# A change to a kernel

A Trainium2 kernel in Tile for eight cores. Each change is traced through the code before it is run; then its result is given, and at the end why.

## The inputs

From the reference program:

~~~python
D_MODEL = 1024
BATCH = 1
SEQ = 512
DEPTH = 2
GRID_W = 64
HEAD_DIM = 64
EPS = 1e-6
NA_HEADS = 6
NA_WIN_H = 8
NA_WIN_W = 16
A_WIDTH = NA_HEADS * HEAD_DIM
MLA_HEADS = 6
MLA_Q_RANK = 256
MLA_KV_RANK = 128
MLA_NOPE = 64
MLA_ROPE = 32
MLA_QK = MLA_NOPE + MLA_ROPE
MLA_V = 64
B_WIDTH = MLA_HEADS * MLA_V
ROPE_THETA = 10000.0
Q_BLOCK = 128
CONV_GROUPS = 4
CONV_CH = CONV_GROUPS * HEAD_DIM
CONV_W = 3
C_WIDTH = CONV_CH
D_MIX = A_WIDTH + B_WIDTH + C_WIDTH
IN_SIZES = (A_WIDTH, A_WIDTH, A_WIDTH, MLA_Q_RANK, MLA_KV_RANK, MLA_ROPE, C_WIDTH, C_WIDTH, C_WIDTH)
IN_COLS = sum(IN_SIZES)
N_EXPERTS = 16
EXPERT_FF = 1024
CAPACITY_FACTOR = 2
kernel_name = 'hybrid_natten_mla_shortconv_ec_moe'
_drawn_inputs = setup_float32
def setup_float32(seed: int = 0) -> dict:
    key = jax.random.key(0)
    ks = jax.random.split(key, 22)
    f32 = jnp.float32
    def nrm(k, shape, scale):
        return jax.random.normal(k, shape, f32) * scale
    def gain(k, shape):
        return 1.0 + 0.05 * jax.random.normal(k, shape, f32)
    res_scale = (2 * DEPTH) ** -0.5
    return {
        'x': nrm(ks[0], (BATCH, SEQ, D_MODEL), 1.0),
        'norm_mix': gain(ks[1], (DEPTH, D_MODEL)),
        'w_in': nrm(ks[2], (DEPTH, D_MODEL, IN_COLS), D_MODEL ** -0.5),
        'q_norm_a': gain(ks[3], (DEPTH, HEAD_DIM)),
        'k_norm_a': gain(ks[4], (DEPTH, HEAD_DIM)),
        'rpb': nrm(ks[5], (DEPTH, NA_HEADS, 2 * NA_WIN_H - 1, 2 * NA_WIN_W - 1), 0.1),
        'cq_norm': gain(ks[6], (DEPTH, MLA_Q_RANK)),
        'w_uq': nrm(ks[7], (DEPTH, MLA_Q_RANK, MLA_HEADS * MLA_QK), MLA_Q_RANK ** -0.5),
        'ckv_norm': gain(ks[8], (DEPTH, MLA_KV_RANK)),
        'w_ukv': nrm(ks[9], (DEPTH, MLA_KV_RANK, MLA_HEADS * (MLA_NOPE + MLA_V)), MLA_KV_RANK ** -0.5),
        'q_norm_b': gain(ks[10], (DEPTH, MLA_QK)),
        'k_norm_b': gain(ks[11], (DEPTH, MLA_QK)),
        'conv_w': nrm(ks[12], (DEPTH, CONV_W, CONV_CH), CONV_W ** -0.5),
        'out_norm': gain(ks[13], (DEPTH, D_MIX)),
        'w_out': nrm(ks[14], (DEPTH, D_MIX, D_MODEL), D_MIX ** -0.5 * res_scale),
        'norm_ffn': gain(ks[15], (DEPTH, D_MODEL)),
        'w_router': nrm(ks[16], (DEPTH, D_MODEL, N_EXPERTS), D_MODEL ** -0.5),
        'b_router': nrm(ks[17], (DEPTH, N_EXPERTS), 0.01),
        'w_gate': nrm(ks[18], (DEPTH, N_EXPERTS, D_MODEL, EXPERT_FF), D_MODEL ** -0.5),
        'w_up': nrm(ks[19], (DEPTH, N_EXPERTS, D_MODEL, EXPERT_FF), D_MODEL ** -0.5),
        'w_down': nrm(ks[20], (DEPTH, N_EXPERTS, EXPERT_FF, D_MODEL), EXPERT_FF ** -0.5),
    }
def setup_float32(seed=0):
    import zlib
    import numpy as np
    out = dict(_drawn_inputs(seed))
    spreads = {}
    factors = {'b_router': 22.387}
    for name, (base, spread) in spreads.items():
        noise = np.random.default_rng([zlib.crc32(name.encode()), seed]).standard_normal(out[name].shape)
        drawn = base * np.exp(spread * noise) if base else spread * noise
        out[name] = jnp.asarray(drawn.astype(out[name].dtype))
    for name, factor in factors.items():
        out[name] = (out[name] * factor).astype(out[name].dtype)
    return out
def setup_inputs():
    return {k: jnp.asarray(v).astype(jnp.bfloat16) for k, v in setup_float32(0).items()}
~~~

## The kernel

This version passes the check below. Parts that the changes do not touch are left out, as marked.

~~~python
import ml_dtypes
import numpy as np
import concourse.bass as bass
from concourse import mybir
F32 = mybir.dt.float32
BF = mybir.dt.bfloat16
ALU = mybir.AluOpType
AF = mybir.ActivationFunctionType
AX = mybir.AxisListType
ALL = ("core_a", "core_b", "hbm")
GROUPS = [list(range(8))]
NEG = -30000.0
# ... lines 13 to 17 left out
def _consts():
# ... lines 19 to 21 left out
    ident = np.eye(128, dtype=np.float32)
    iota = np.broadcast_to(np.arange(64, dtype=np.float32), (128, 64))
    cl, r = lo // 8, lo % 8
    krsel = np.zeros((128, 64), np.float32)
    for i in range(32):
        krsel[i, i] = 1.0
# ... lines 28 to 35 left out
    BO = (hi[:, None] == hi[None, :]).astype(np.float32)
    I2 = (lo[:, None] == np.arange(64)[None, :]).astype(np.float32)
    R = np.arange(8)
# ... lines 39 to 46 left out
    T = np.arange(4)[None, :] * 128 + p[:, None]
# ... lines 48 to 57 left out
def bc(ap, n):
    return ap.unsqueeze(len(ap.shape)).to_broadcast(list(ap.shape) + [n])
def kernel(tc, ins, outs):
    nc = tc.nc
    V, A, G, SP = nc.vector, nc.scalar, nc.gpsimd, nc.sync
# ... lines 63 to 72 left out
    def dap(name, off, dims):
        return bass.AP(ins[name], off, dims)
    def sync_dep(a, b):
        tc.add_manual_dep(a.ins, b.ins.name, mybir.DependencyInfo(mybir.DependencyClass.Sync, mybir.DependencyReason.DATA), reason="pace")
    with tc.sbuf_pool(name="sb", bufs=1) as sb, tc.sbuf_pool(name="wk", bufs=2) as wk, tc.sbuf_pool(name="f2p", bufs=4) as f2p, tc.sbuf_pool(name="rg", bufs=NRING) as rg, tc.psum_pool(name="pp", bufs=7) as pp, tc.psum_pool(name="pw", bufs=1) as pw:
        def ps(dt=F32):
            return pp.tile([128, 512 if dt == F32 else 1024], dt, name="ps", tag="ps")
        def f2(name):
            return f2p.tile([128, 512], F32, name=name, tag="f2")
# ... lines 82 to 89 left out
        ring = {}
# ... lines 91 to 96 left out
        def load_unit(u):
            w = rg.tile([128, 8, 512], BF, name="ring", tag="ring")
# ... lines 99 to 109 left out
            elif u[0] == "na":
# ... lines 111 to 113 left out
                for t in range(3):
                    ds.append(wdma(w[:, :, 192 + t * 32:224 + t * 32], src[:, :, bass.ds(pid * 32 + (1568 + t * 256), 32)]))
            elif u[0] == "w_down":
                src = ins["w_down"][l, u[2]].rearrange("(k p) f -> p k f", p=128)
                for dh in range(2):
                    o = dh * 512 + u[3] * 256
                    ds.append(wdma(w[:, :, dh * 256:dh * 256 + 256], src[:, :, o:o + 256]))
            else:
                src = ins[u[0]][l, u[2]].rearrange("(k p) f -> p k f", p=128)
                for q in range(2):
                    ds.append(wdma(w[:, 4 * q:4 * q + 4, :], src[:, 4 * q:4 * q + 4, u[3] * 512:u[3] * 512 + 512]))
            ring[u] = w
            return ds
        def prefetch(n, gate=None):
            for _ in range(n):
                if nxt[0] < len(units):
                    ds = load_unit(units[nxt[0]])
                    if gate is not None:
                        for d in ds[:4]:
                            sync_dep(d, gate)
                        gate = None
                    nxt[0] += 1
        A.preload_act_table_set("natural_log_exp_and_others")
        xb = sb.tile([128, 512], BF, name="xb")
        xv = ins["x"][0].rearrange("(r n c) (h f) -> n h c r f", r=8, n=8, c=8, h=2)
        cf = sb.tile([128, cf_np.shape[1]], F32, name="cf")
        grow = sb.tile([128, 2, 2, 512], BF, name="grow")
        cbf = sb.tile([128, cbf_np.shape[1]], BF, name="cbf")
        A.dma_start(out=xb[0:64, :], in_=xv[bass.ds(pid, 1), 0].squeeze(0))
        A.dma_start(out=xb[64:128, :], in_=xv[bass.ds(pid, 1), 1].squeeze(0))
        SP.dma_start(out=cf[:, 0:136], in_=cf_d[:, 0:136])
# ... lines 145 to 150 stand in the diff
            SP.dma_start(out=w16[:, l], in_=dap("rpb", l * 2790, [[31, 8], [465, 6], [1, 248]]))
        oneh = sb.tile([8, 56], BF, name="oneh")
        SP.dma_start(out=oneh[:], in_=oneh_d[:, :])
        prefetch(1, gd)
        prc = sb.tile([6, 128], BF, name="prc")
        pq = sb.tile([128, 6], F32, name="pq")
        G.dma_start(out=prc[0:4, :], in_=ins["cq_norm"][:, :].rearrange("l (h p) -> (l h) p", p=128))
        G.dma_start(out=prc[4:6, :], in_=ins["ckv_norm"][:, :])
        wuq_b = sb.tile([128, 2, 2, 96], BF, name="wuq_b")
        for l in range(2):
# ... lines 161 to 168 stand in the diff
        prg = sb.tile([12, 128], BF, name="prg")
        def mid_params(gate):
            d = SP.dma_start(out=rot[:, 0:256].rearrange("p (b c) -> p b c", b=4), in_=rot_d[:, :, :])
            sync_dep(d, gate)
# ... lines 173 to 184 stand in the diff
        def late_params(gate):
            d = SP.dma_start(out=cf[:, 136:], in_=cf_d[:, 136:])
            sync_dep(d, gate)
            for l in range(2):
                for z in range(2):
                    SP.dma_start(out=prg[6 * l:6 * l + 6, z * 64:z * 64 + 64], in_=dap("out_norm", l * 1024 + z * 384, [[64, 6], [1, 64]]))
            SP.dma_start(out=brow[:], in_=dap("b_router", 0, [[0, 128], [16, 2], [1, 16]]))
            for l in range(2):
                SP.dma_start(out=wr[:, l], in_=ins["w_router"][l].rearrange("(k p) e -> p k e", p=128))
            for h in range(2):
                SP.dma_start(out=grow[h * 64:(h + 1) * 64, 1], in_=dap("norm_ffn", h * 512, [[0, 64], [1024, 2], [1, 512]]))
            SP.dma_start(out=idxrow[:], in_=idxrow_d[:, :])
        J = cf[:, 0:128]
        neps, sqn, e1, e64, e96, e256, e384, ec1 = (cf[:, 128 + i:129 + i] for i in range(8))
        identf = cf[:, 136:264]
        BO = cf[:, 264:392]
# ... lines 201 to 204 left out
        ident = cbf[:, 0:128]
        iota = cbf[:, 128:192]
        krsel = cbf[0:32, 192:256]
        x = sb.tile([128, 512], F32, name="x")
        def allgather(out_ap, in_ap, pat, key="repeat"):
            with tc.collective(replica_groups=GROUPS, shared_outs=[out_ap], sems=1) as cc:
                inc = cc.remote_dma_broadcast_einops(out_ap, in_ap, remote_sem=cc.sems[0], **{key: pat})
# ... lines 212 to 218 stand in the diff
        lastexp = [None]
        class PE:
            @staticmethod
            def matmul(*a, **k):
                lastpe[0] = nc.tensor.matmul(*a, **k)
                return lastpe[0]
            @staticmethod
            def transpose(*a, **k):
                lastpe[0] = nc.tensor.transpose(*a, **k)
                return lastpe[0]
        T = PE
        def warm(n, after=None):
            with tc.issue_after(lastpe[0].ins):
                for i in range(n):
                    w = nc.tensor.matmul(wps[:], lhsT=ident, rhs=grow[:, 0].rearrange("p l f -> p (l f)")[:, 0:512], start=True, stop=True)
                    if after is not None and i == 0:
                        sync_dep(w, after)
            lastpe[0] = w
        def norm(gi, l, x):
            junk = wk.tile([128, 512], BF, name="junk", tag="junk")
            ss = wk.tile([128, 2], F32, name="ss", tag="ss")
            p = ps()
            np_ = 2 if (gi == 0 and l) else 1
            for h in range(np_):
                o = slice(h * 512 // np_, (h + 1) * 512 // np_)
                A.activation(junk[:, o], x[:, o], AF.Square, scale=1.0 / 32.0, accum_out=ss[:, h:h + 1])
                T.matmul(p[:, 0:1], lhsT=J, rhs=ss[:, h:h + 1], start=(h == 0), stop=(h == np_ - 1))
            if gi or l:
                warm(5)
            r = wk.tile([128, 1], F32, name="r", tag="r")
            rsq(r[:], p[:, 0:1], e1)
            hn = sb.tile([128, 512], BF, name="hn", tag="hn")
            V.scalar_tensor_tensor(out=hn[:], in0=x[:], scalar=r[:], in1=grow[:, gi, l, :], op0=ALU.mult, op1=ALU.mult)
            pt = ps(BF)
            for c in range(4):
                T.transpose(pt[:, c * 128:(c + 1) * 128], hn[:, c * 128:(c + 1) * 128], ident)
            hT = sb.tile([128, 4, 128], BF, name="hT", tag="hT")
            hTop[0] = V.tensor_copy(hT[:].rearrange("p c t -> p (c t)"), pt[:, 0:512])
            warm(2)
            return hn, hT
        def softmax(S, n, lsum, j):
            nm = wk.tile([128, 1], F32, name="nm", tag="nm")
            V.tensor_reduce(out=nm[:], in_=S[:, 0:n], axis=AX.X, op=ALU.max, negate=True)
            P = wk.tile([128, 512], BF, name="P", tag="P", bufs=3)
# ... lines 263 to 278 stand in the diff
        gkb = sb.tile([96, 2], F32, name="gkb")
        gcv = sb.tile([128, 4], F32, name="gcv")
# ... lines 281 to 287 stand in the diff
        V.memset(w16t[:], 0.0)
        biasM = sb.tile([128, 2, 4, 256], BF, name="biasM")
        tau = sb.tile([128, 8, 512], BF, name="tau")
        def derive_a():
            pt = ps(BF)
            T.transpose(pt[:, 0:6], prc[:], ident[0:6, 0:6])
            V.tensor_copy(pq[:], pt[:, 0:6])
            for l in range(2):
                for k in range(2):
                    A.activation(wuq[:, l, k, 0:96], wuq_b[:, l, k, :], AF.Copy, scale=pq[:, 2 * l + k:2 * l + k + 1])
                A.activation(wukv[:, l], wukv[:, l], AF.Copy, scale=pq[:, 4 + l:5 + l])
# ... lines 299 to 301 left out
        def derive_b():
            pt = ps(BF)
            T.transpose(pt[:, 0:32], prm[:], ident[0:32, 0:32])
            V.tensor_copy(pc[:], pt[:, 0:32])
            V.tensor_tensor(out=gka[:], in0=pc[0:64, 6:8], in1=pc[0:64, 8:10], op=ALU.mult)
            V.tensor_scalar(out=gka[:], in0=gka[:], scalar1=8.0, scalar2=None, op0=ALU.mult)
            V.memset(gkb[:], 96.0 ** 0.5)
# ... lines 309 to 327 stand in the diff
            for i in range(4):
# ... lines 329 to 334 stand in the diff
                V.tensor_scalar(out=tau[:, R, :], in0=idxrow[:], scalar1=idxcol[:, R:R + 1], scalar2=-1e-36, op0=ALU.is_lt, op1=ALU.mult)
        for l in range(2):
            wl, wn = ring["lat", l], ring["na", l]
            hn, hT = norm(0, l, Xp if l else xb)
            with tc.issue_after(hTop[0].ins):
                V.tensor_copy(x[:], Xp[:] if l else xb[:])
            agT = sb.tile([128, 8, 4, 128], BF, name="agT", tag="bigA")
            allgather(agT[:].rearrange("p r c t -> p r (c t)"), hT[:].rearrange("p c t -> p (c t)"), "R p f -> S p R f")
            def hk(k):
                return hT[:, k % 4, (k // 4) * 64:(k // 4) * 64 + 64]
            def ak(R, k):
                return agT[:, R, k % 4, (k // 4) * 64:(k // 4) * 64 + 64]
            if l == 0:
                mid_params(hTop[0])
                derive_a()
            P3 = ps()
            for k in range(8):
                T.matmul(P3[0:64, 0:256], lhsT=hk(k), rhs=wl[:, k, 0:256], start=(k == 0), stop=(k == 7))
# ... lines 353 to 358 stand in the diff
            A.activation(junk[64:128, 0:128], P3[64:128, 128:256], AF.Square, accum_out=st[64:128, :])
            V.tensor_copy(X[64:128, 0:32], P3[64:128, 256:288])
            rc_ = wk.tile([128, 1], F32, name="rc_", tag="rc_")
            rsq(rc_[:], st[:], neps)
            V.tensor_scalar(out=X[0:64, :], in0=P3[0:64, 0:256], scalar1=rc_[0:64, :], scalar2=sqn[0:64, :], op0=ALU.mult, op1=ALU.mult)
            V.tensor_scalar(out=X[64:128, 128:256], in0=P3[64:128, 128:256], scalar1=rc_[64:128, :], scalar2=sqn[64:128, :], op0=ALU.mult, op1=ALU.mult)
            pt = ps(BF)
            for c in range(2):
                T.transpose(pt[:, c * 128:(c + 1) * 128], X[:, c * 128:(c + 1) * 128], ident)
            cT = sb.tile([128, 256], BF, name="cT", tag="cT")
            V.tensor_copy(cT[:], pt[:, 0:256])
# ... lines 370 to 376 stand in the diff
            for b in range(4):
                for k in range(8):
                    for g in range(2):
                        m = T.matmul(PA[g * 64:g * 64 + 64, b * 128:b * 128 + 128], lhsT=ak(2 * b + g, k), rhs=wn[:, k, 0:128], start=(k == 0), stop=(k == 7))
                        if b == 2 and k == g == 0:
                            gate = m
            for b in range(4):
                for k in range(8):
                    for g in range(2):
                        T.matmul(PV[g * 64:g * 64 + 64, b * 128:b * 128 + 64], lhsT=ak(2 * b + g, k), rhs=wn[:, k, 128:192], start=(k == 0), stop=(k == 7))
# ... lines 387 to 394 stand in the diff
            V.tensor_reduce(out=ssa[:], in_=sqa[:].rearrange("p (j c) -> p j c", j=8), axis=AX.X, op=ALU.add)
            ra_ = wk.tile([128, 8], F32, name="ra_", tag="ra_")
            rsq(ra_[:], ssa[:], e64)
            ah = sb.tile([128, 8, 64], BF, name="ah", tag="ah")
            V.tensor_tensor(out=ah[:], in0=PA[:].rearrange("p (j c) -> p j c", j=8), in1=bc(ra_[:], 64), op=ALU.mult)
            PQ, PK = ps(), ps()
            for b in range(4):
# ... lines 402 to 412 stand in the diff
            for b in range(4):
                for i in range(2):
                    T.transpose(pta[0:64, i * 512 + b * 128:i * 512 + b * 128 + 128], ah[:, 2 * b + i, :], ident)
# ... lines 416 to 429 stand in the diff
            G.tensor_copy(vx[0:64, 0:3, :], vN[0:64, 1:4, 0, :])
            G.tensor_copy(vx[64:128, 1:4, :], vN[64:128, 0:3, 0, :])
            qk = sb.tile([128, 2, 4, 96], BF, name="qk", tag="qk")
            rp = f2("rp")
            rpv = rp[:].rearrange("p (i b c) -> p i b c", i=2, b=4)
            ssb = wk.tile([128, 8], F32, name="ssb", tag="ssb")
            for i, PX in enumerate((PQ, PK)):
                PXv = PX[:].rearrange("p (b c) -> p b c", b=4)
                sq = f2("sq")
                sqv = sq[:, 0:384].rearrange("p (b c) -> p b c", b=4)
# ... lines 440 to 457 stand in the diff
                    T.transpose(ptb[0:96, i * 512 + b * 128:i * 512 + b * 128 + 128], qk[:, i, b, :], ident)
            qTb = sb.tile([96, 512], BF, name="qTb", tag="qTb")
            kTb = sb.tile([96, 512], BF, name="kTb", tag="kTb")
            A.activation(kTb[:], ptb[0:96, 512:1024], AF.Copy, scale=gkb[:, l:l + 1])
            V.tensor_copy(qTb[:], ptb[0:96, 0:512])
            lsum = wk.tile([128, 8], F32, name="lsum", tag="lsum")
            O = ps()
            SM = [None] * 4
            def smla(b):
                SM[b] = ps()
# ... lines 468 to 496 stand in the diff
            yv = sb.tile([128, 2, 64], BF, name="yv", tag="yv")
            G.dma_start(out=yv[:], in_=cvD[l][:, :, :].rearrange("(h j) p f -> (j p) h f", h=2))
            for b in range(4):
# ... lines 500 to 515 stand in the diff
            V.tensor_tensor(out=o[:].rearrange("p b (i c) -> p (b i) c", i=2), in0=O[:].rearrange("p (j c) -> p j c", j=8), in1=bc(linv[:], 64), op=ALU.mult)
            pt = ps(BF)
            for b in range(4):
# ... lines 519 to 544 stand in the diff
            for h in range(2):
                T.matmul(pcv[:, 0:64], lhsT=oneb[:], rhs=ysq[:, h, :], start=(h == 0), stop=(h == 1))
            rcv = wk.tile([128, 64], F32, name="rcv", tag="rcv")
            rsq(rcv[:], pcv[:, 0:64], e256)
# ... lines 549 to 565 stand in the diff
            L = ps()
            for d in range(2):
                for k in range(8):
                    T.matmul(L[d * 64:d * 64 + 64, 0:16], lhsT=hk(k), rhs=wr[:, l, k, :], start=(k == 0), stop=(k == 7))
            warm(10)
            lg = wk.tile([128, 16], F32, name="lg", tag="lg")
            V.tensor_tensor(out=lg[:], in0=L[:, 0:16], in1=brow[:, l, :], op=ALU.add)
            nm = wk.tile([128, 1], F32, name="nm", tag="nm")
            V.tensor_reduce(out=nm[:], in_=lg[:], axis=AX.X, op=ALU.max, negate=True)
            ex = wk.tile([128, 8, 2], F32, name="ex", tag="ex")
            es = wk.tile([128, 1], F32, name="es", tag="es")
            A.activation(ex[:].rearrange("p s e -> p (s e)"), lg[:], AF.Exp, bias=nm[:], accum_out=es[:])
            rs = wk.tile([128, 1], F32, name="rs", tag="rs")
            V.reciprocal(out=rs[:], in_=es[:])
            affp = sb.tile([128, 8], F32, name="affp", tag="affp")
            for e in range(2):
                V.tensor_scalar(out=affp[e * 64:e * 64 + 64, :], in0=ex[e * 64:e * 64 + 64, :, e], scalar1=rs[e * 64:e * 64 + 64, :], scalar2=None, op0=ALU.mult)
            acol = sb.tile([128, 8], F32, name="acol", tag="acol")
            allgather(acol[:], affp[:], "R p S -> S p R", key="rearrange")
            agH = sb.tile([128, 8, 512], BF, name="agH", tag="bigB")
            allgather(agH[:], hn[:], "R p f -> S p R f")
            dgf = f2("dg")
            dg = dgf[:].rearrange("p (r t) -> p r t", r=8)
            gate = V.tensor_tensor(out=dg, in0=I2.unsqueeze(1).to_broadcast([128, 8, 64]), in1=bc(acol[:], 64), op=ALU.mult)
            A2 = ps()
            T.matmul(A2[:, :], lhsT=BO, rhs=dgf[:], start=True, stop=True)
            rk = sb.tile([128, 2, 8], F32, name="rk", tag="rk")
            G.tensor_copy(rk[:, :, 4:8], acol[:].rearrange("p (h r) -> p h r", h=2))
            D = ps()
            Ds = sb.tile([128, 2, 2, 8], F32, name="Ds", tag="Ds")
            Sm = sb.tile([128, 8, 2, 64], BF, name="Sm", tag="Sm")
            for R in range(8):
                junk = wk.tile([128, 512], BF, name="junk", tag="junk")
                rkop = V.scalar_tensor_tensor(out=junk[:], in0=A2[:, :], scalar=acol[:, R:R + 1], in1=tau[:, R, :], op0=ALU.subtract, op1=ALU.is_gt, accum_out=rk[:, R // 4, R % 4:R % 4 + 1])
                if R in (0, 2, 4, 6):
                    warm(3, rkop)
                if R == 2:
                    gate = rkop
                if R % 4 == 3:
# ... lines 605 to 610 left out
                    else:
                        sd = sb.tile([128, 4, 2, 64], BF, name="sd", tag="sd")
                        for i in range(4):
                            for e in range(2):
                                A.activation(sd[:, i, e, :], iota, AF.Abs, scale=-1.0, bias=Ds[:, 0, e, i:i + 1])
                        A.activation(Sm[:, 0:4], sd[:], AF.Relu, scale=-1.0, bias=ec1)
            warm(3)
            depth[0] = 3
            prefetch(3 if l else 6, gate)
            depth[0] = 2
            abf = sb.tile([128, 8, 2], BF, name="abf", tag="abf")
            G.tensor_copy(abf[:].rearrange("p (h r) e -> p h e r", h=2), Ds[:, :, :, 4:8])
            xsT = sb.tile([128, 8, 128], BF, name="xsT", tag="xsT")
            for dh in range(2):
                Gp = ps()
                for c in range(4):
                    for R in range(8):
                        T.matmul(Gp[:, c * 128:c * 128 + 128], lhsT=agH[dh * 64:dh * 64 + 64, R, c * 128:c * 128 + 128], rhs=Sm[dh * 64:dh * 64 + 64, R].rearrange("p e s -> p (e s)"), start=(R == 0), stop=(R == 7))
                A.copy(xsT[:, 4 * dh:4 * dh + 2, :].rearrange("p c t -> p (c t)"), Gp[:, 0:256])
                V.tensor_copy(xsT[:, 4 * dh + 2:4 * dh + 4, :].rearrange("p c t -> p (c t)"), Gp[:, 256:512])
            Hgu = {}
            for nm_ in ("w_gate", "w_up"):
                for e in range(2):
                    H = Hgu[nm_, e] = ps()
                    for f in range(8):
                        w = ring[nm_, l, e, f // 4]
                        for k in range(8):
                            T.matmul(H[:, f * 64:f * 64 + 64], lhsT=w[:, k, (f % 4) * 128:(f % 4) * 128 + 128], rhs=xsT[:, k, e * 64:e * 64 + 64], start=(k == 0), stop=(k == 7))
            hTe = []
            for e in range(2):
                sg, vv = f2("sg"), f2("vv")
                A.activation(sg[:], Hgu["w_gate", e][:], AF.Exp, scale=-1.0)
# ... lines 643 to 649 stand in the diff
            for R in range(8):
                T.transpose(pt[:, R * 64:R * 64 + 64], Sm[0:64, R].rearrange("p e s -> p (e s)"), ident[0:64, 0:64])
            STm = sb.tile([128, 8, 64], BF, name="STm", tag="STm")
            A.copy(STm[:].rearrange("p r t -> p (r t)"), pt[:, 0:512])
            gp = ps()
            for R in range(8):
                T.matmul(gp[:, 0:2], lhsT=Sm[0:64, R].rearrange("p e s -> p (e s)"), rhs=abf[0:64, R, :], start=(R == 0), stop=(R == 7))
            gc = sb.tile([128, 1], F32, name="gc", tag="gc")
            for e in range(2):
                V.tensor_scalar(out=gc[e * 64:e * 64 + 64, :], in0=gp[e * 64:e * 64 + 64, e:e + 1], scalar1=1.0, scalar2=None, op0=ALU.mult)
# ... lines 660 to 662 left out
            Yp = [ps(), ps()]
            def down(a, f0, f1):
                for f in range(f0, f1):
                    for e in range(2):
                        T.matmul(Yp[a][e * 64:e * 64 + 64, :], lhsT=hTe[e][:, f, :], rhs=ring["w_down", l, e, a][:, f, :], start=(f == 0), stop=(f == 7))
            def combine(a):
                for S2 in range(4):
                    C = ps()
                    for S in (2 * S2, 2 * S2 + 1):
                        for dh in range(2):
                            T.matmul(C[dh * 64:dh * 64 + 64, S % 2 * 256:S % 2 * 256 + 256], lhsT=STm[:, S, :], rhs=ysg[:, a, dh * 256:dh * 256 + 256], start=True, stop=True)
                    dst = cs[:, a, 2 * S2:2 * S2 + 2, :].rearrange("p s f -> p (s f)")
                    last = (V.tensor_copy if S2 % 2 else A.copy)(dst, C[:, :])
                allgather(rc[:, a], cs[:, a], "R p S f -> S p R f", key="rearrange")
                return last
            down(0, 0, 8)
            A.activation(ysg[:, 0], Yp[0][:, :], AF.Copy, scale=gc[:])
            down(1, 0, 4)
            combine(0)
# ... lines 682 to 690 stand in the diff
                    m = T.matmul(Xp[:, o], lhsT=ident, rhs=rc[:, a, R, :], start=False, stop=(R == 7), skip_group_check=True)
                if l:
                    (V.tensor_copy if a else A.copy)(xb[:, o], Xp[:, o])
            if l == 0:
                prefetch(2, m)
            warm(3)
        fin = sb.tile([64, 8, 2, 512], BF, name="fin", tag="bigA")
        with tc.collective(replica_groups=GROUPS, shared_outs=[fin[:]], sems=1) as cc:
            inc = 0
            for h in range(2):
                inc += cc.remote_dma_broadcast_einops(fin[:, :, h, :], xb[h * 64:h * 64 + 64, :], remote_sem=cc.sems[0], repeat="R p f -> S p R f")
            cc.wait_inc(cc.sems[0], inc, acquire=[fin[:]])
        ov = outs[0][0].rearrange("(r n c) f -> n c r f", r=8, n=8, c=8)
        for n in range(8):
            (SP, A)[n % 2].dma_start(out=ov[n], in_=fin[:, n].rearrange("p h f -> p (h f)"))
~~~

## The check

Each version is built for the chip and then run in the instruction-level simulator with its race detector on. The run must end, and the outputs must be finite and agree with the reference within bounds. A version can fail by a data race, a semaphore race, a deadlock, NaN or inf, wrong values, a read of memory that it has not written, or a refusal by the build. The simulator fills memory that was never written with NaN and refuses most reads of bytes that still belong to an earlier tile. Tile gives a tile its slot at its first write; tiles of one tag take their slots in the order in which the code first writes them, while other ready work may be reordered; a deadlock over slots is found when the kernel is built.

## Change 1, to the kernel above

~~~diff
--- before.py
+++ after.py
@@ -145,6 +145,10 @@
         for h in range(2):
             gd = SP.dma_start(out=grow[h * 64:(h + 1) * 64, 0], in_=dap("norm_mix", h * 512, [[0, 64], [1024, 2], [1, 512]]))
         gd = A.dma_start(out=cbf[:], in_=cbf_d[:, :])
+        prm = sb.tile([32, 128], BF, name="prm")
+        V.memset(prm[:], 0.0)
+        A.dma_start(out=prm[14:20, 0:32], in_=ins["conv_w"][:, :, :].rearrange("l t c -> (l t) c"))
+        A.dma_start(out=prm[20:24, :], in_=dap("out_norm", 768, [[1024, 2], [128, 2], [1, 128]]))
         prefetch(1)
         w16 = sb.tile([8, 2, 6, 248], BF, name="w16", tag="bigB")
         for l in range(2):
@@ -161,8 +165,8 @@
             G.dma_start(out=wuq_b[:, l], in_=ins["w_uq"][l].rearrange("(k p) c -> p k c", p=128)[:, :, bass.ds(hd * 96, 96)])
         wukv = sb.tile([128, 2, 128], BF, name="wukv")
         G.dma_start(out=wukv[:], in_=ins["w_ukv"][:, :, bass.ds(hd * 128, 128)].rearrange("l p c -> p l c"))
-        prm = sb.tile([32, 128], BF, name="prm")
-        G.memset(prm[:], 0.0)
+        for i, nm in enumerate(("q_norm_a", "k_norm_a", "q_norm_b", "k_norm_b")):
+            G.dma_start(out=prm[6 + 2 * i:8 + 2 * i, 0:96 if i > 1 else 64], in_=ins[nm][:, :])
         rot = f2("rot")
         ropg = sb.tile([128, 2, 2, 32], BF, name="ropg")
         mask = sb.tile([128, 4, 256], BF, name="mask", tag="mask")
@@ -173,12 +177,6 @@
             for i, nm in enumerate(("q_norm_b", "k_norm_b")):
                 SP.dma_start(out=ropg[:, i], in_=dap(nm, 64, [[0, 128], [96, 2], [1, 32]]))
             SP.dma_start(out=mask[:], in_=mask_d[:, :, :])
-            SP.dma_start(out=prm[6:8, 0:64], in_=ins["q_norm_a"][:, :])
-            SP.dma_start(out=prm[8:10, 0:64], in_=ins["k_norm_a"][:, :])
-            SP.dma_start(out=prm[10:12, 0:96], in_=ins["q_norm_b"][:, :])
-            SP.dma_start(out=prm[12:14, 0:96], in_=ins["k_norm_b"][:, :])
-            SP.dma_start(out=prm[14:20, 0:32], in_=ins["conv_w"][:, :, :].rearrange("l t c -> (l t) c"))
-            SP.dma_start(out=prm[20:24, :], in_=dap("out_norm", 768, [[1024, 2], [128, 2], [1, 128]]))
         brow = sb.tile([128, 2, 16], BF, name="brow")
         wr = sb.tile([128, 2, 8, 16], BF, name="wr")
         idxrow = f2("idxrow")
@@ -212,7 +210,7 @@
                 cc.wait_inc(cc.sems[0], inc if isinstance(inc, int) else 16, acquire=[out_ap])
         def rsq(out, in_, bias, scale=1.0):
             A.activation(out, in_, AF.Ln, bias=bias, scale=scale)
-            A.activation(out, out, AF.Exp, scale=-0.5)
+            return A.activation(out, out, AF.Exp, scale=-0.5)
         wps = pw.tile([128, 512], F32, name="warm")
         lastpe = [None]
         hTop = [None]
@@ -263,16 +261,16 @@
             lastexp[0] = A.activation(P[:, 0:n], S[:, 0:n], AF.Exp, bias=nm[:], accum_out=lsum[:, j:j + 1])
             return P
         X = sb.tile([128, 256], BF, name="Xc")
-        G.memset(X[64:128, 0:128], 0.0)
+        V.memset(X[64:128, 0:128], 0.0)
         kTa = sb.tile([64, 640], BF, name="kTa")
-        G.memset(kTa[:, 0:64], 0.0)
-        G.memset(kTa[:, 576:640], 0.0)
+        V.memset(kTa[:, 0:64], 0.0)
+        V.memset(kTa[:, 576:640], 0.0)
         vx = sb.tile([128, 4, 64], BF, name="vx")
-        G.memset(vx[0:64, 3], 0.0)
-        G.memset(vx[64:128, 0], 0.0)
+        V.memset(vx[0:64, 3], 0.0)
+        V.memset(vx[64:128, 0], 0.0)
         up = sb.tile([32, 528], BF, name="up")
-        G.memset(up[:, 0:1], 0.0)
-        G.memset(up[:, 527:528], 0.0)
+        V.memset(up[:, 0:1], 0.0)
+        V.memset(up[:, 527:528], 0.0)
         pc = sb.tile([128, 32], F32, name="pc")
         pg = sb.tile([128, 12], F32, name="pg")
         gka = sb.tile([64, 2], F32, name="gka")
@@ -281,7 +279,6 @@
         dgw = sb.tile([32, 6, 32], BF, name="dgw")
         bob = sb.tile([128, 128], BF, name="bob")
         oneb = sb.tile([128, 128], BF, name="oneb")
-        G.memset(oneb[:], 1.0)
         rope = sb.tile([128, 2, 2, 4, 64], F32, name="rope")
         wuq = sb.tile([128, 2, 2, 128], BF, name="wuq")
         w16t = sb.tile([8, 2, 47, 8], BF, name="w16t")
@@ -309,19 +306,24 @@
             V.tensor_tensor(out=gkb[0:64, :], in0=pc[0:64, 10:12], in1=pc[0:64, 12:14], op=ALU.mult)
             V.tensor_scalar(out=gkb[0:64, :], in0=gkb[0:64, :], scalar1=96.0 ** 0.5, scalar2=None, op0=ALU.mult)
             V.tensor_scalar(out=gcv[:], in0=pc[:, 20:24], scalar1=16.0, scalar2=None, op0=ALU.mult)
-            for t in range(6):
+            for t in range(3):
                 G.tensor_tensor(out=dgw[:, t], in0=ident[0:32, 0:32], in1=pc[0:32, 14 + t:15 + t].to_broadcast([32, 32]), op=ALU.mult)
-        def derive_rope():
+        def derive_rope(E, l):
             rv = rot[:, 0:256].rearrange("p (b c) -> p b c", b=4)
-            for l in range(2):
+            if True:
                 for i in range(2):
                     for o0, o1, i0, i1 in ((0, 32, 0, 32), (32, 48, 16, 32), (48, 64, 0, 16)):
-                        V.tensor_tensor(out=rope[:, i, l, :, o0:o1], in0=rv[:, :, o0:o1], in1=ropg[:, i, l, i0:i1].unsqueeze(1).to_broadcast([128, 4, i1 - i0]), op=ALU.mult)
+                        E.tensor_tensor(out=rope[:, i, l, :, o0:o1], in0=rv[:, :, o0:o1], in1=ropg[:, i, l, i0:i1].unsqueeze(1).to_broadcast([128, 4, i1 - i0]), op=ALU.mult)
         def derive_c():
             pt = ps(BF)
             T.transpose(pt[:, 0:12], prg[:], ident[0:12, 0:12])
             V.tensor_scalar(out=pg[:], in0=pt[:, 0:12], scalar1=384.0 ** 0.5, scalar2=None, op0=ALU.mult)
-            G.tensor_copy(bob[:], BO)
+            V.tensor_copy(bob[:], BO)
+            V.memset(oneb[:], 1.0)
+        def derive_d():
+            derive_rope(G, 1)
+            for t in range(3, 6):
+                G.tensor_tensor(out=dgw[:, t], in0=ident[0:32, 0:32], in1=pc[0:32, 14 + t:15 + t].to_broadcast([32, 32]), op=ALU.mult)
         def derive_bias(l):
             V.tensor_copy(w16t[:, l, 8:39], w16[:, l, bass.ds(hd, 1), :].squeeze(1).rearrange("p (k o) -> p o k", k=8))
             pb = ps()
@@ -329,6 +331,8 @@
                 for g in range(4):
                     c = 4 * g + i
                     T.matmul(pb[32 * g:32 * g + 32, 0:256], lhsT=oneh[:, 24 - 8 * i:56 - 8 * i], rhs=w16t[:, l, 15 - c:47 - c, :].rearrange("p o k -> p (o k)"), start=(i == 0), stop=(i == 3), tile_position=(0, 32 * g))
+            return pb
+        def derive_mask(l, pb):
             V.tensor_tensor(out=biasM[:, l], in0=mask[:], in1=pb[:, 0:256].unsqueeze(1).to_broadcast([128, 4, 256]), op=ALU.add)
         def derive_tau():
             for R in range(8):
@@ -353,6 +357,8 @@
                 T.matmul(P3[64:128, 128:288], lhsT=hk(k), rhs=wl[:, k, 256:416], start=(k == 0), stop=(k == 7))
             if l:
                 warm(5)
+            else:
+                pb0 = derive_bias(0)
             st = wk.tile([128, 1], F32, name="st", tag="st")
             junk = wk.tile([128, 512], BF, name="junk", tag="junk")
             A.activation(junk[0:64, 0:256], P3[0:64, 0:256], AF.Square, accum_out=st[0:64, :])
@@ -370,7 +376,7 @@
             if l:
                 warm(8)
             else:
-                derive_rope()
+                derive_rope(V, 0)
             agL = sb.tile([128, 8, 2, 128], BF, name="agL", tag="agL")
             allgather(agL[:].rearrange("p r c t -> p r (c t)"), cT[:], "R p f -> S p R f")
             PA, PV = ps(), ps()
@@ -387,8 +393,6 @@
             if l == 0:
                 late_params(gate)
             prefetch(6 if l else 5, gate)
-            if l == 0:
-                derive_bias(0)
             sqa = f2("sqa")
             A.activation(sqa[:], PA[:], AF.Square)
             ssa = wk.tile([128, 8], F32, name="ssa", tag="ssa")
@@ -402,11 +406,9 @@
                 for k in range(2):
                     for g in range(2):
                         T.matmul(PQ[g * 64:g * 64 + 64, b * 128:b * 128 + 128], lhsT=agL[:, 2 * b + g, k, 0:64], rhs=wuq[:, l, k, :], start=(k == 0), stop=(k == 1))
-                for g in range(2):
-                    o = slice(g * 64, g * 64 + 64)
-                    T.matmul(PK[o, b * 128:b * 128 + 64], lhsT=agL[:, 2 * b + g, 1, 64:128], rhs=wukv[:, l, 0:64], start=True, stop=True)
-                    T.matmul(PV[o, b * 128 + 64:b * 128 + 128], lhsT=agL[:, 2 * b + g, 1, 64:128], rhs=wukv[:, l, 64:128], start=True, stop=True)
-                    T.matmul(PK[o, b * 128 + 64:b * 128 + 128], lhsT=agL[0:32, 2 * b + g, 0, 64:128], rhs=krsel, start=True, stop=True)
+                for PX, o, lt, w in ((PK, 0, (1, slice(0, 128)), wukv[:, l, 0:64]), (PV, 64, (1, slice(0, 128)), wukv[:, l, 64:128]), (PK, 64, (0, slice(0, 32)), krsel)):
+                    for g in range(2):
+                        T.matmul(PX[g * 64:g * 64 + 64, b * 128 + o:b * 128 + o + 64], lhsT=agL[lt[1], 2 * b + g, lt[0], 64:128], rhs=w, start=True, stop=True)
             if l == 0:
                 derive_b()
             pta = ps(BF)
@@ -416,14 +418,14 @@
             qTa = sb.tile([64, 512], BF, name="qTa", tag="qTa")
             A.activation(kTa[:, 64:576], pta[0:64, 512:1024], AF.Copy, scale=gka[:, l:l + 1])
             V.tensor_copy(qTa[:], pta[0:64, 0:512])
+            SA = [ps(), ps()]
+            for b in range(4):
+                Sv = SA[b // 2][:, b % 2 * 256:b % 2 * 256 + 256]
+                T.matmul(Sv, lhsT=ident, rhs=biasM[:, l, b, :], start=True, stop=False)
+                T.matmul(Sv, lhsT=qTa[:, b * 128:b * 128 + 128], rhs=kTa[:, b * 128:b * 128 + 256], start=False, stop=True)
             PC = ps()
             for k in range(8):
                 T.matmul(PC[0:96, :].rearrange("p (r t) -> p r t", r=8), lhsT=wn[:, k, 192:288], rhs=agT[:, :, k % 4, (k // 4) * 64:(k // 4) * 64 + 64], start=(k == 0), stop=(k == 7))
-            SA = [ps(), ps()]
-            for b in range(4):
-                Sv = SA[b // 2][:, b % 2 * 256:b % 2 * 256 + 256]
-                T.matmul(Sv, lhsT=ident, rhs=biasM[:, l, b, :], start=True, stop=False)
-                T.matmul(Sv, lhsT=qTa[:, b * 128:b * 128 + 128], rhs=kTa[:, b * 128:b * 128 + 256], start=False, stop=True)
             PVv = PV[:].rearrange("p (b i c) -> p b i c", b=4, i=2)
             vN = sb.tile([128, 4, 2, 64], BF, name="vN", tag="vN")
             A.copy(vN[:], PVv)
@@ -440,18 +442,21 @@
                 A.activation(sqv, PXv[:, :, 0:96], AF.Square)
                 V.tensor_tensor(out=rpv[:, i], in0=PXv[:, :, 64:128], in1=rope[:, i, l], op=ALU.mult)
                 V.tensor_reduce(out=ssb[:, 4 * i:4 * i + 4], in_=sqv, axis=AX.X, op=ALU.add)
+            rb = wk.tile([128, 8], F32, name="rb", tag="rb")
+            rbo = rsq(rb[:], ssb[:], e96)
+            if l == 0:
+                derive_mask(0, pb0)
             ccs, bcs = f2("ccs"), f2("bcs")
-            A.copy(ccs[0:32, :], PC[64:96, :])
-            A.copy(bcs[0:32, :], PC[32:64, :])
-            rb = wk.tile([128, 8], F32, name="rb", tag="rb")
-            rsq(rb[:], ssb[:], e96)
+            with tc.issue_after(rbo.ins):
+                A.copy(ccs[0:32, :], PC[64:96, :])
+                A.copy(bcs[0:32, :], PC[32:64, :])
             rr = f2("rr")
             rrv = rr[:, 0:256].rearrange("p (j c) -> p j c", j=8)
             rpj = rp[:].rearrange("p (j c) -> p j c", j=8)
             G.tensor_tensor(out=rrv, in0=rpj[:, :, 0:32], in1=rpj[:, :, 32:64], op=ALU.add)
             for i, PX in enumerate((PQ, PK)):
                 V.tensor_tensor(out=qk[:, i, :, 0:64], in0=PX[:].rearrange("p (b c) -> p b c", b=4)[:, :, 0:64], in1=bc(rb[:, 4 * i:4 * i + 4], 64), op=ALU.mult)
-            V.tensor_tensor(out=qk[:].rearrange("p i b c -> p (i b) c")[:, :, 64:96], in0=rrv, in1=bc(rb[:], 32), op=ALU.mult)
+            qko = V.tensor_tensor(out=qk[:].rearrange("p i b c -> p (i b) c")[:, :, 64:96], in0=rrv, in1=bc(rb[:], 32), op=ALU.mult)
             ptb = ps(BF)
             for i in range(2):
                 for b in range(4):
@@ -468,29 +473,39 @@
                 T.matmul(SM[b][:, :], lhsT=qTb[:, b * 128:b * 128 + 128], rhs=kTb[:], start=True, stop=True)
             smla(0)
             smla(1)
-            V.tensor_tensor(out=up[:, 8:520], in0=PC[0:32, :], in1=ccs[0:32, :], op=ALU.mult)
+            nma = wk.tile([128, 4], F32, name="nma", tag="nma")
+            with tc.issue_after(qko.ins):
+                for i in range(2):
+                    V.tensor_reduce(out=nma[:, 2 * i:2 * i + 2], in_=SA[i][:].rearrange("p (b k) -> p b k", b=2), axis=AX.X, op=ALU.max, negate=True)
+                V.tensor_tensor(out=up[:, 8:520], in0=PC[0:32, :], in1=ccs[0:32, :], op=ALU.mult)
             G.tensor_copy(up[:, 1:8], up[:, 512:519])
             G.tensor_copy(up[:, 520:527], up[:, 9:16])
-            nma = wk.tile([128, 4], F32, name="nma", tag="nma")
-            for i in range(2):
-                V.tensor_reduce(out=nma[:, 2 * i:2 * i + 2], in_=SA[i][:].rearrange("p (b k) -> p b k", b=2), axis=AX.X, op=ALU.max, negate=True)
-            for b in range(4):
-                P = wk.tile([128, 256], BF, name="Pa", tag="Pa")
-                pex = A.activation(P[:], SA[b // 2][:, b % 2 * 256:b % 2 * 256 + 256], AF.Exp, bias=nma[:, b:b + 1], accum_out=lsum[:, 2 * b:2 * b + 1])
-                pt = ps(BF)
-                T.transpose(pt[:, 0:128], P[:, 64:192], ident)
-                T.transpose(pt[64:128, 128:256], P[:, 0:64], ident)
-                T.transpose(pt[0:64, 128:256], P[:, 192:256], ident)
-                PT = wk.tile([128, 2, 128], BF, name="PTa", tag="PTa")
-                V.tensor_copy(PT[:].rearrange("p c t -> p (c t)"), pt[:, 0:256])
-                T.matmul(O[:, b * 128:b * 128 + 64], lhsT=PT[:, 0, :], rhs=vN[:, b, 0, :], start=True, stop=False)
-                T.matmul(O[:, b * 128:b * 128 + 64], lhsT=PT[:, 1, :], rhs=vx[:, b, :], start=False, stop=True)
+            pt = ps(BF)
+            Pas = []
+            for b in range(4):
+                P = wk.tile([128, 256], BF, name="Pa", tag="Pa", bufs=4)
+                A.activation(P[:], SA[b // 2][:, b % 2 * 256:b % 2 * 256 + 256], AF.Exp, bias=nma[:, b:b + 1], accum_out=lsum[:, 2 * b:2 * b + 1])
+                Pas.append(P)
+            for b in range(4):
+                P, z = Pas[b], b * 256
+                T.transpose(pt[:, z:z + 128], P[:, 64:192], ident)
+                T.transpose(pt[64:128, z + 128:z + 256], P[:, 0:64], ident)
+                T.transpose(pt[0:64, z + 128:z + 256], P[:, 192:256], ident)
             smla(2)
             smla(3)
-            Ps = [softmax(SM[b], 512, lsum, 2 * b + 1) for b in range(2)]
             PY = ps()
             for t in range(3):
                 T.matmul(PY[0:32, :], lhsT=dgw[:, 3 * l + t, :], rhs=up[:, 8 * t:8 * t + 512], start=(t == 0), stop=(t == 2))
+            PTs = []
+            for h in range(2):
+                PT = wk.tile([128, 2, 2, 128], BF, name="PTa", tag="PTa")
+                V.tensor_copy(PT[:].rearrange("p b c t -> p (b c t)"), pt[:, h * 512:h * 512 + 512])
+                PTs.append(PT)
+            Ps = [softmax(SM[b], 512, lsum, 2 * b + 1) for b in range(2)]
+            for b in range(4):
+                PT = PTs[b // 2]
+                T.matmul(O[:, b * 128:b * 128 + 64], lhsT=PT[:, b % 2, 0, :], rhs=vN[:, b, 0, :], start=True, stop=False)
+                T.matmul(O[:, b * 128:b * 128 + 64], lhsT=PT[:, b % 2, 1, :], rhs=vx[:, b, :], start=False, stop=True)
             yb = sb.tile([32, 512], BF, name="yb", tag="yb")
             V.tensor_tensor(out=yb[:], in0=PY[0:32, :], in1=bcs[0:32, :], op=ALU.mult)
             allgather(cvD[l][:, :, :], yb[:].rearrange("p (s f) -> p s f", s=8), "R p S f -> S R p f", key="rearrange")
@@ -500,16 +515,20 @@
                 P = Ps[b]
                 if b + 2 < 4:
                     Ps.append(softmax(SM[b + 2], 512, lsum, 2 * b + 5))
-                pt = ps(BF)
+                if b % 2 == 0:
+                    pt = ps(BF)
+                z = b % 2 * 512
                 for c in range(4):
-                    T.transpose(pt[:, c * 128:(c + 1) * 128], P[:, c * 128:(c + 1) * 128], ident)
+                    T.transpose(pt[:, z + c * 128:z + (c + 1) * 128], P[:, c * 128:(c + 1) * 128], ident)
                 PT = wk.tile([128, 4, 128], BF, name="PT", tag="PT")
                 if b % 2:
-                    A.copy(PT[:].rearrange("p c t -> p (c t)"), pt[:, 0:512])
+                    A.copy(PT[:].rearrange("p c t -> p (c t)"), pt[:, z:z + 512])
                 else:
-                    V.tensor_copy(PT[:].rearrange("p c t -> p (c t)"), pt[:, 0:512])
+                    V.tensor_copy(PT[:].rearrange("p c t -> p (c t)"), pt[:, z:z + 512])
                 for c in range(4):
                     T.matmul(O[:, b * 128 + 64:b * 128 + 128], lhsT=PT[:, c, :], rhs=vN[:, c, 1, :], start=(c == 0), stop=(c == 3))
+            if l == 0:
+                derive_c()
             linv = wk.tile([128, 8], F32, name="linv", tag="linv")
             V.reciprocal(out=linv[:], in_=lsum[:])
             o = sb.tile([128, 4, 128], BF, name="o", tag="o")
@@ -519,26 +538,12 @@
                 T.transpose(pt[:, b * 128:b * 128 + 128], o[:, b, :], ident)
             oT = sb.tile([128, 8, 64], BF, name="oT", tag="oT")
             V.tensor_copy(oT[:].rearrange("p s t -> p (s t)"), pt[:, 0:512])
-            rcO = sb.tile([128, 8, 64], BF, name="rcO", tag="rcO")
-            allgather(rcO[:], oT[:], "R p S f -> S p R f", key="rearrange")
-            if l == 0:
-                derive_c()
-                derive_bias(1)
-            sqo = wk.tile([128, 512], BF, name="junk", tag="junk")
-            sqov = sqo[:, 0:384].rearrange("p (r t) -> p r t", r=6)
-            gate = A.activation(sqov, rcO[:, 0:6, :], AF.Square)
-            po = ps()
-            for R in range(6):
-                T.matmul(po[:, 0:64], lhsT=bob[:], rhs=sqov[:, R, :], start=(R == 0), stop=(R == 5))
-            warm(4)
-            ro = wk.tile([128, 64], F32, name="ro", tag="ro")
-            rsq(ro[:], po[:, 0:64], e384)
-            mO = sb.tile([128, 6, 64], BF, name="mO", tag="mO")
-            og = f2("og")
-            ogv = og[:, 0:384].rearrange("p (r t) -> p r t", r=6)
-            V.tensor_tensor(out=ogv, in0=rcO[:, 0:6, :], in1=bc(pg[:, 6 * l:6 * l + 6], 64), op=ALU.mult)
-            mop = V.tensor_tensor(out=mO[:], in0=ogv, in1=ro[:].unsqueeze(1).to_broadcast([128, 6, 64]), op=ALU.mult)
-            prefetch(4, gate)
+            wo = [ring["out", l, dh] for dh in range(2)]
+            Y = ps()
+            T.matmul(Y[:, :], lhsT=identf, rhs=x[:], start=True, stop=False, skip_group_check=True)
+            def outp(lt, kk, stop):
+                for dh in range(2):
+                    T.matmul(Y[dh * 64:dh * 64 + 64, :], lhsT=lt, rhs=wo[dh][:, kk, :], start=False, stop=stop, skip_group_check=True)
             ysq = wk.tile([128, 2, 64], BF, name="ysq", tag="ysq")
             A.activation(ysq[:], yv[:], AF.Square)
             pcv = ps()
@@ -549,17 +554,34 @@
             yT = sb.tile([128, 2, 64], BF, name="yT", tag="yT")
             for h in range(2):
                 V.scalar_tensor_tensor(out=yT[:, h, :], in0=yv[:, h, :], scalar=gcv[:, 2 * l + h:2 * l + h + 1], in1=rcv[:], op0=ALU.mult, op1=ALU.mult)
-            wo = [ring["out", l, dh] for dh in range(2)]
-            Y = ps()
-            T.matmul(Y[:, :], lhsT=identf, rhs=x[:], start=True, stop=False, skip_group_check=True)
-            chunks = [(yT[:, h, :], 6 + h) for h in range(2)] + [(mO[:, R, :], R) for R in range(6)]
-            for i, (lt, kk) in enumerate(chunks):
-                for dh in range(2):
-                    T.matmul(Y[dh * 64:dh * 64 + 64, :], lhsT=lt, rhs=wo[dh][:, kk, :], start=False, stop=(i == 7), skip_group_check=True)
+            if l == 0:
+                pb1 = derive_bias(1)
+            rcO = sb.tile([128, 8, 64], BF, name="rcO", tag="rcO")
+            allgather(rcO[:], oT[:], "R p S f -> S p R f", key="rearrange")
+            sqo = wk.tile([128, 512], BF, name="junk", tag="junk")
+            sqov = sqo[:, 0:384].rearrange("p (r t) -> p r t", r=6)
+            gate = A.activation(sqov, rcO[:, 0:6, :], AF.Square)
+            po = ps()
+            for R in range(6):
+                T.matmul(po[:, 0:64], lhsT=bob[:], rhs=sqov[:, R, :], start=(R == 0), stop=(R == 5))
+            for h in range(2):
+                outp(yT[:, h, :], 6 + h, False)
+            ro = wk.tile([128, 64], F32, name="ro", tag="ro")
+            rsq(ro[:], po[:, 0:64], e384)
+            mO = sb.tile([128, 6, 64], BF, name="mO", tag="mO")
+            og = f2("og")
+            ogv = og[:, 0:384].rearrange("p (r t) -> p r t", r=6)
+            V.tensor_tensor(out=ogv, in0=rcO[:, 0:6, :], in1=bc(pg[:, 6 * l:6 * l + 6], 64), op=ALU.mult)
+            mop = V.tensor_tensor(out=mO[:], in0=ogv, in1=ro[:].unsqueeze(1).to_broadcast([128, 6, 64]), op=ALU.mult)
+            prefetch(4, gate)
+            for R in range(6):
+                outp(mO[:, R, :], R, R == 5)
             warm(5)
             if l == 0:
                 with tc.issue_after(mop.ins):
                     derive_tau()
+                    derive_mask(1, pb1)
+                    derive_d()
             hn, hT = norm(1, l, Y)
             with tc.issue_after(hTop[0].ins):
                 V.tensor_copy(x[:], Y[:])
@@ -643,7 +665,7 @@
                 A.activation(sg[:], sg[:], AF.Ln, bias=ec1)
                 A.activation(sg[:], sg[:], AF.Exp, scale=-1.0)
                 V.tensor_tensor(out=vv[:], in0=sg[:], in1=Hgu["w_gate", e][:], op=ALU.mult)
-                h_ = wk.tile([128, 8, 64], BF, name="hTe", tag="hTe")
+                h_ = wk.tile([128, 8, 64], BF, name="hTe", tag="PT")
                 V.tensor_tensor(out=h_[:].rearrange("p f t -> p (f t)"), in0=vv[:], in1=Hgu["w_up", e][:], op=ALU.mult)
                 hTe.append(h_)
             pt = ps(BF)
@@ -682,9 +704,9 @@
             down(1, 4, 8)
             V.tensor_scalar(out=ysg[:, 1], in0=Yp[1][:, :], scalar1=gc[:], scalar2=None, op0=ALU.mult)
             last = combine(1)
-            warm(4, last)
             Xp = ps()
             T.matmul(Xp[:, :], lhsT=identf, rhs=x[:], start=True, stop=False, skip_group_check=True)
+            warm(4, last)
             for a in range(2):
                 o = slice(a * 256, a * 256 + 256)
                 for R in range(8):
~~~

### Trace

1. Hunks, in order.
- Startup: `prm` allocated earlier, `V.memset`, two DMAs on ACT; the four norm rows go to the GpSimd queue; the SP copies leave `mid_params`.
- `rsq` returns its Exp.
- Memsets of `X`, `kTa`, `vx`, `up` go from G to V; `oneb` is set in `derive_c`.
- `dgw` and `rope` are split by layer; `derive_d` is new and reads `rot` (tag `f2`).
- `derive_bias` is split: matmuls return `pb` (tag `ps`), `derive_mask` writes `biasM`.
- l = 0: `pb0` after P3; `derive_rope(V, 0)`; `derive_bias(0)` removed after `prefetch`.
- PK/PV matmul order changes.
- `SA` matmuls move before `PC`.
- `derive_mask(0, pb0)` comes after `rb`; `ccs`/`bcs` get `issue_after(rbo)`; `qko` is named; `nma` and `up` get `issue_after(qko)`.
- Softmax A: one `pt` bank, `Pa` with bufs=4, two-block `PTa`.
- Softmax B: one `pt` per two blocks.
- Out projection: `Y` early, gather later, `pb1`, `derive_mask(1, pb1)`, `derive_d`.
- `hTe` takes tag `PT`; `warm(4, last)` follows the first `Xp` matmul.

2. `prm`. `V.memset(prm[:], 0.0)` precedes every DMA into it. Rows: 14:20 and 20:24 on ACT; i = 0 gives 6:8 with 64 columns, i = 1 gives 8:10, i = 2 gives 10:12 with 96, i = 3 gives 12:14. These equal the removed SP rows. `T.transpose(pt[:, 0:32], prm[:], ...)` in `derive_b` reads them later through tracked dependencies. Closed by those rows.

3. Split constants. `dgw` 0..2 are written in `derive_b`, and l = 0 reads `3 * l + t` = 0..2. Entries 3..5 come from `derive_d`, traced in l = 0, and l = 1 reads them. `rope[:, :, 0]` is written by `derive_rope(V, 0)`, before the loop over PQ and PK. `bob` and `oneb` are written in `derive_c`, traced before `pcv` and `po`. The G operands of `derive_d` are all SBUF, which matters because GpSimd cannot touch PSUM. No fault here.

4. `biasM`. Who writes `biasM[:, 0]` before `T.matmul(Sv, lhsT=ident, rhs=biasM[:, l, b, :], start=True, stop=False)` at l = 0? The only printed writer is `derive_mask`. The old `derive_bias(0)` wrote it directly after `prefetch`, ahead of SA. The new call `derive_mask(0, pb0)` stands after `rbo = rsq(rb[:], ssb[:], e96)`, which follows the SA loop, the PC matmuls and the PQ/PK loop. In code order the four matmuls b = 0..3 read `biasM[:, 0]` with no writer in front of them, so the later write is ordered behind those reads. No memset of `biasM` is printed after its `sb.tile`. The suspicion holds: the read meets never-written memory if the program reaches the simulator.

5. PSUM slots, 7 in tag `ps`. At PC of l = 0: `pb0`, PV, PQ, PK, SA0, SA1, PC make 7; PA has gone after `ah` and `pta` after `qTa`. `ptb` waits for `vN` (PV) or `derive_mask` (`pb0`), both ready. After `qk`: SA0, SA1, PC, `ptb`, O, SM0, SM1 make 7; then `pt` takes the slot of `ptb`, freed by `kTb` and `qTb`. `smla(2)`, `smla(3)` and PY take SA0, SA1 and PC, if the Exps and `up`, `ccs`, `bcs` can run. Counting alone gives no cycle here; whether `up` can run is the next step.

6. `f2` slots: `f2p` has bufs=4. The l = 0 tiles up to `rr`, in order of first write from `rot` on, are `rot` (`mid_params`), `idxrow` (`late_params`), `sqa`, `sq`, `rp`, `sq`, `ccs`, `bcs`, `rr`.
- `rot`: its last readers are the G instructions of `derive_rope(G, 1)`. They stand inside `with tc.issue_after(mop.ins)`, but that edge binds only instructions on `mop`'s engine, V. These are on G and need only `rot` and `ropg`, so they may be taken early. `rot` is therefore not necessarily held.
- `idxrow`: read by `V.tensor_scalar(out=tau[:, R, :], in0=idxrow[:], ...)`, on V and inside that block, so not before `mop`. `mop` needs `rcO`, hence `oT`, `O` and the whole attention. `idxrow` is held throughout.

7. Three slots remain at best for the rest. `sqa` goes after its reduce. `sq` (i = 0), `rp`, then `sq` (i = 1) fit; both `sq` tiles die at their `tensor_reduce`. `ccs` and `bcs` then fill the remaining two: `idxrow`, `rp`, `ccs`, `bcs` make 4. `rr` needs a slot. Which of the four can leave?
- `rp` leaves after `G.tensor_tensor(out=rrv, in0=rpj[...], in1=rpj[...])`, the instruction that waits for the slot of `rr`.
- `bcs` leaves after `yb`, which needs PY and thus `up`.
- `ccs` leaves after `V.tensor_tensor(out=up[:, 8:520], in0=PC[0:32, :], in1=ccs[0:32, :])`.
- `idxrow` leaves after `mop`.

8. Can `up` run first? Formerly it depended only on PC and `ccs`, so it could be taken ahead, freeing `ccs` for `rr`. Now it stands in `with tc.issue_after(qko.ins)`, both on V, so it goes behind `qko`. And `qko` is `V.tensor_tensor(out=qk[...][:, :, 64:96], in0=rrv, ...)`, which reads `rr`. The ring is closed: `rr` waits for `ccs` to leave, `ccs` for `up`, `up` for `qko`, `qko` for `rr`. Reordering does not help, since `ccs` and `bcs` get their slots before `rr` in code order. If `rot` is still held, it stops one tile sooner, at `bcs`. The cycle stands on every schedule.

9. Remaining places. `pt` of softmax A: z = 768 for b = 3, ending at 1024 bf16 = 2 KiB, one bank. PT halves of 512 columns match `[128, 2, 2, 128]`. Softmax B uses z = 0 and 512, also within one bank. `hTe` and PT are both 1 KiB per partition, with two slots and two `hTe` tiles alive while no PT is. `outp` gives stop only at R = 5; all its writes follow the identity start into Y, and `warm` writes its own bank. `Xp` before `warm(4, last)`: separate banks as well. The new `Pa` and `PTa` space is a few KiB; the total cannot be formed because `NRING` is not printed.

10. Weighing. Two faults are certain: the `f2` slot cycle of steps 7 and 8, and the read of unwritten `biasM` of step 4. The slot cycle is found when the kernel is built; the unwritten read would be met in the simulator, which comes after. The printed lines do not show whether the builder objects earlier to the read of `biasM`, so that is the smaller alternative. The forecast is a deadlock over the `f2` slots at build.

Verdict before the run: it deadlocks (chance of passing: 2 in 100).

### Result

The version deadlocked.

~~~text
concourse.bass_interp.DeadlockException: Deadlock detected!
Tile rr_573 (needed by I-574, InstTensorTensor from kernel.py::456) is waiting for a slot of tag 'f2' of pool 'f2p' (bufs=4); all of that tag's slots are held by bcs_570, ccs_569, idxrow_168, rp_555.
If the tiles on a line above must be live at the same time, raise bufs= for their tag or give some of them another tag.
Core 0, ins I-577, InstTensorTensor from kernel.py::459 deadlocked waiting for instruction I-574, InstTensorTensor from kernel.py::456 to complete in instruction I-577
Core 0, ins I-579, InstMatmult from kernel.py::225 deadlocked waiting for instruction I-577, InstTensorTensor from kernel.py::459 to complete in instruction I-579
Core 0, ins I-580, InstMatmult from kernel.py::225 deadlocked waiting for instruction I-577, InstTensorTensor from kernel.py::459 to complete in instruction I-580
Core 0, ins I-580, InstMatmult from kernel.py::225 deadlocked waiting for instruction I-579, InstMatmult from kernel.py::225 to start in instruction I-580
Core 0, ins I-581, InstMatmult from kernel.py::225 deadlocked waiting for instruction I-579, InstMatmult from kernel.py::225 to start in instruction I-581
Core 0, ins I-582, InstMatmult from kernel.py::225 deadlocked waiting for instruction I-579, InstMatmult from 
~~~

## Trying a fix

Steps 7 and 8 found it: `rr_573`, needed by I-574, waits on `bcs_570`, `ccs_569`, `idxrow_168`, `rp_555`; the message is cut after I-581. Writing `rr` first keeps `up` behind `qko`. Step 4's late `derive_mask(0, pb0)` remains; it must precede the `SA` reads.

~~~diff
--- before.py
+++ after.py
@@ -419,4 +419,6 @@
             A.activation(kTa[:, 64:576], pta[0:64, 512:1024], AF.Copy, scale=gka[:, l:l + 1])
             V.tensor_copy(qTa[:], pta[0:64, 0:512])
+            if l == 0:
+                derive_mask(0, pb0)
             SA = [ps(), ps()]
             for b in range(4):
@@ -445,14 +447,12 @@
             rb = wk.tile([128, 8], F32, name="rb", tag="rb")
             rbo = rsq(rb[:], ssb[:], e96)
-            if l == 0:
-                derive_mask(0, pb0)
+            rr = f2("rr")
+            rrv = rr[:, 0:256].rearrange("p (j c) -> p j c", j=8)
+            rpj = rp[:].rearrange("p (j c) -> p j c", j=8)
+            G.tensor_tensor(out=rrv, in0=rpj[:, :, 0:32], in1=rpj[:, :, 32:64], op=ALU.add)
             ccs, bcs = f2("ccs"), f2("bcs")
             with tc.issue_after(rbo.ins):
                 A.copy(ccs[0:32, :], PC[64:96, :])
                 A.copy(bcs[0:32, :], PC[32:64, :])
-            rr = f2("rr")
-            rrv = rr[:, 0:256].rearrange("p (j c) -> p j c", j=8)
-            rpj = rp[:].rearrange("p (j c) -> p j c", j=8)
-            G.tensor_tensor(out=rrv, in0=rpj[:, :, 0:32], in1=rpj[:, :, 32:64], op=ALU.add)
             for i, PX in enumerate((PQ, PK)):
                 V.tensor_tensor(out=qk[:, i, :, 0:64], in0=PX[:].rearrange("p (b c) -> p b c", b=4)[:, :, 0:64], in1=bc(rb[:, 4 * i:4 * i + 4], 64), op=ALU.mult)
~~~

`rr` takes the slot of a dead `sq`; its add frees `rp`, and `qko` frees `rr`, so `ccs` and `bcs` fit beside `idxrow`, even with `rot` held. The mask add now writes `biasM[:, 0]` before its readers and frees `pb0` before SA. No bytes are added. The remaining risk is a second fault in the large change, such as ring slots in left-out lines; a pass is likely. Chance of passing: 84 in 100.

The patched version passed the check.

The run confirms that the patched version builds and passes with both edits; it was not run on a chip. The patch cures the slot ring: the tile order changes and `up` stays behind `qko`. The moved `derive_mask(0, pb0)` cures a read in the code that no run tested alone. Given up are the mask add's place after `rb` and the `ccs`/`bcs` writes ahead of `rr`. Taking `up` out of its block is another place to mend, which was not run.

## Why change 1 failed

A slot of tag `f2` returns only when its tile's last reader has run, and first writes keep their code order, as the section on the check says. Here `rr` needed the slot of `ccs`, whose last reader `up` was put behind `qko`, which reads `rr`. So when all slots of a tag are held and no other one can come free first, an edge on a holder's last reader must not start at an instruction that needs the tag's next tile, directly or through others.

In the passing kernel the same four tiles could be live, but `up` needed only `PC` and `ccs` and could go first. There too, `derive_bias(0)` wrote `biasM[:, 0]` ahead of the SA matmuls.

On a chip. The build stops while the instructions are being ordered, so no program exists and nothing reaches a chip.

The trace in hindsight. The forecast was right. Steps 6 to 8 decided it, and `rot` is not among the holders, which settles that doubt.

Step 5 is false in "SA0, SA1, PC, `ptb`, O, SM0, SM1 make 7": `O` is first written after `PY`, so it holds no slot there; of the tiles named at most six are held, and `pt` need not take `ptb`'s. The ring does not rest on it.

Step 4's second fault, SA reading `biasM[:, 0]` ahead of `derive_mask(0, pb0)`, stands in the code but was never run alone. Step 9 left the space total open because `NRING` is not printed.

To carry over. When an added ordering edge delays the last reader of a pooled tile, list which tiles of that tag are live at the next first write. If they fill every slot and no other can leave first, check that the edge's source does not need that new tile, directly or through other instructions.
